# A change to a kernel

A Trainium2 kernel in raw Bass. Each change is traced through the code before it is run; then its result is given, and at the end why.

## The inputs

From the reference program:

~~~python
D_MODEL = 2048
BATCH = 1
SEQ = 256
DEPTH = 1
HEAD_DIM = 64
N_HEADS_TOTAL = D_MODEL // HEAD_DIM
N_HEADS_A = N_HEADS_TOTAL // 4
N_KV_A = N_HEADS_A // 4
N_HEADS_B = N_HEADS_TOTAL // 4
N_HEADS_C = N_HEADS_TOTAL // 2
BLOCK = 128
WINDOW_A = 128
DILATED_PAIRS = ((128, 1), (512, 4), (2048, 16))
N_BUCKETS = 32
T5_MAX_DIST = 2048
D_FF = 256 * (-(-(8 * D_MODEL // 3) // 256))
CONV_WIDTH = 3
EPS = 1e-6
NEG_INF = -1e30
A_Q = N_HEADS_A * HEAD_DIM
A_KV = N_KV_A * HEAD_DIM
B_W = N_HEADS_B * HEAD_DIM
C_W = N_HEADS_C * HEAD_DIM
IN_WIDTH = A_Q + 2 * A_KV + 3 * B_W + 3 * C_W
MIX_WIDTH = A_Q + B_W + C_W
DEPTH_2 = 2
GRID_W = 64
CTX_LEN = 256
N_MIXERS = 2
N_POOL_LAYERS = (DEPTH_2 + N_MIXERS - 1) // N_MIXERS
N_MLA_LAYERS = DEPTH_2 // N_MIXERS
POOL_WIDTH = D_MODEL
POOL_GROUPS = 4
POOL_GROUP_DIM = POOL_WIDTH // POOL_GROUPS
POOL_WINDOWS = (2, 4, 8, 16)
MLA_HEADS = 16
Q_LORA_RANK = 512
KV_LORA_RANK = 512
QK_NOPE_DIM = 128
QK_ROPE_DIM = 64
V_HEAD_DIM = 128
def setup_inputs(seed=0):
    out = dict(first_inputs(seed))
    for name, value in second_inputs(seed + 1).items():
        if name != "x":
            out[name + "_2"] = value
    return out
def setup_inputs(seed=0):
    import zlib
    import numpy as np
    out = dict(_drawn_inputs(seed))
    spreads = {}
    factors = {'a_q_gain': 6.169,
     'a_k_gain': 7.846,
     'a_sinks': 40.955,
     'c_q_gain': 4.794,
     'c_k_gain': 5.183,
     'mix_out_gain': 3.412,
     'ffn_norm': 4.783,
     'conv_b': 4.823,
     'ada_b_2': 35.284,
     'pool_b_grp_2': 64.0,
     'mla_q_norm_2': 34.713,
     'ctx_2': 2.82,
     'pre_norm_2': 5.004,
     'post_norm_2': 8.0,
     'pool_scale_2': 8.0,
     'mla_kv_norm_2': 8.0}
    for name, (base, spread) in spreads.items():
        noise = np.random.default_rng([zlib.crc32(name.encode()), seed]).standard_normal(out[name].shape)
        drawn = base * np.exp(spread * noise) if base else spread * noise
        out[name] = __import__('jax').numpy.asarray(drawn.astype(out[name].dtype))
    for name, factor in factors.items():
        out[name] = (out[name] * factor).astype(out[name].dtype)
    return out
~~~

## The kernel

This version passes the check below. Parts that the changes do not touch are left out, as marked.

~~~python
import math
from contextlib import ExitStack
import numpy as np
import concourse.bass as bass
from concourse import mybir
F32 = mybir.dt.float32
F32R = mybir.dt.float32r
ALU = mybir.AluOpType
ACT = mybir.ActivationFunctionType
AX_X = mybir.AxisListType.X
P = 128
KIB = 1024
D = 2048
KT = D // P
SEQ = 256
TT = SEQ // P
NT = 2 * TT
HD = 64
HEADS_A, KV_A, HEADS_B, HEADS_C = 8, 2, 8, 16
IN_W = 5376
# ... lines 21 to 25 left out
D_FF = 5632
FT = D_FF // P
N_UP = D_FF // 512
# ... lines 29 to 31 left out
NEG = -1e30
W = 512
W_IN = 448
RING = 4
CK_T = 2
CH = KT // CK_T
PAIR = 2
FREE = 1
Q_RANK, KV_RANK, NOPE, ROPE, VD, MLA_H = 512, 512, 128, 64, 128, 16
# ... lines 41 to 44 left out
POOL_G, POOL_WINDOWS = 4, (2, 4, 8, 16)
# ... lines 46 to 48 left out
def turn_order(n_weights, ada_after):
# ... lines 50 to 84 stand in the diff
    n = 0
# ... lines 86 to 88 left out
def place(order, j):
    return order.index((False, j)) if (False, j) in order else len(order)
# ... lines 91 to 125 left out
    before = np.where(i[:, None] < i[None, :], 0.0, NEG)
# ... lines 127 to 149 left out
        self.rows = self.means = self.scaled_rows = self.groups = self.shifts = 0
class Norm:
    def __init__(self, sig, src, xn, stats, hi, lo, nk, scale, shift=None, tmp=None, own_means=False):
# ... lines 153 to 164 left out
            sig.means += 1
# ... lines 166 to 172 stand in the diff
        base = (nc.sbuf_base + 31) // 32 * 32
        fence_bytes = nc.sbuf_bytes_remaining - 64
        ctx.enter_context(nc.sbuf_tensor("fence", [P, fence_bytes // 4], F32))
        end = base + fence_bytes
# ... lines 177 to 193 left out
        ident, negones = ident2[:, 0:P], ident2[:, P:2 * P]
        cols = keep("cols", [P, VEC_TILES * P])
        adat = keep("adat", [P, 2, 3 * KT, 2])
        csil = keep("csil", [P, 2, KT])
        ada_acc = keep("ada_acc", [P, PAIR, 2, W])
# ... lines 199 to 208 left out
        h_hi = pl("h_hi", [P, KT, SEQ], F32R)
        h_lo = pl("h_lo", [P, KT, SEQ], F32R)
# ... lines 211 to 239 left out
        g_hi = pl("g_hi", [P, FT, SEQ], F32R)
        g_lo = pl("g_lo", [P, FT, SEQ], F32R)
        ustage = pl("ustage", [P, 2, TT, W])
        conv = [ustage[:, w, :, :].rearrange("p a (b n) -> p (a b) n", n=SEQ) for w in range(2)]
        product = conv[0]
        pl = at(0)
        h4_hi = pl("h4_hi", [P, KT, NT * P], F32R)
        h4_lo = pl("h4_lo", [P, KT, NT * P], F32R)
# ... lines 248 to 256 left out
        y_hi = at(0)("y_hi", [P, KT, NT * P], F32R)
        y_lo = at(32)("y_lo", [P, KT, NT * P], F32R)
# ... lines 259 to 305 left out
        ps = ctx.enter_context(nc.psum_tensor("ps", [P, 8, W], F32))
# ... lines 307 to 315 left out
        lo_split = sem("lo_split")
        chunks_used = sem("chunks_used")
# ... lines 318 to 323 left out
        ada_added, ada_turned, ada_taken = sem("ada_added"), sem("ada_turned"), sem("ada_taken")
# ... lines 325 to 333 left out
        attn_added, ffn_added = sem("attn_added"), sem("ffn_added")
        u_staged = [sem("gate_staged"), sem("up_staged")]
        u_turned = [sem("gate_turned"), sem("up_turned")]
        taps = [sem("gate_taps"), sem("up_taps")]
        tap2 = [sem("gate_tap2"), sem("up_tap2")]
        gate_silu, gated, g_hi_done, g_lo_done = sem("gate_silu"), sem("gated"), sem("g_hi_done"), sem("g_lo_done")
# ... lines 340 to 343 left out
        MIX = [(AQ, HEADS_A * HD, 0), (CQ, HEADS_C * HD, 1024), (BQ, HEADS_B * HD, 512)]
# ... lines 345 to 347 left out
        def load_panel(sp, c, slot0, w, col0, width, nk=KT):
            for j in range(nk // CK_T):
                load_chunk(sp, c + j, (slot0 + j) % RING, w[j * CK_T * P:(j + 1) * CK_T * P, bass.ds(col0, width)], width)
# ... lines 351 to 358 left out
        def his(act, first, i, step, a, b):
            for j in range(a, b):
                c = first + j
                if isinstance(i, int) and c + i * step >= N_CHUNKS:
                    continue
                if not is_ada(c):
                    split_hi(act, i * step + c, c % RING, i * (step // RING) + c // RING, ada_behind(c))
# ... lines 366 to 383 left out
        def los(dve, first, i, step, a, b, ada0=0, ada_step=0, slot=None):
            for j in range(a, b):
                c = first + j
                if isinstance(i, int) and c + i * step >= N_CHUNKS:
                    continue
                if is_ada(c):
                    m = STREAM[c][1]
                    n = i * ada_step + ada0 + m // CH
                    ada_chunk(dve, i * step + c, c % RING, i * (step // RING) + c // RING, n, m % CH,
                              m // CH % PAIR if slot is None else slot, n + 1 if slot is None else n + 2)
                else:
                    split_lo(dve, i * step + c, c % RING)
        def by_tokens(pe, c, slot, a_hi, a_lo, kt0, outs, width, first, last, ada=0):
# ... lines 397 to 403 left out
        def by_channels(pe, c, slot, a_hi, a_lo, kt0, bank0, first, last, ada=0):
# ... lines 405 to 410 left out
            mm.then_inc(chunks_used, 1 + ada)
        def panel_by_tokens(pe, first, i, order, j0, a_hi, a_lo, outs, width, nk=KT, before=None):
            n = nk // CK_T
            for j in range(n):
                if before is not None:
# ... lines 416 to 434 stand in the diff
            return RING + n
# ... lines 436 to 454 left out
        TURN_BANKS = 4
# ... lines 456 to 539 left out
        u_ready, pooled, pt_hi_done, pt_lo_done, grouped, gate_silu4, y_gated = (
            sem(n) for n in ("u_ready", "pooled", "pt_hi_done", "pt_lo_done", "grouped", "gate_silu4", "y_gated"))
        y_hi_done, y_lo_done = sem("y_hi_done"), sem("y_lo_done")
        yout_taken = [sem("yout_taken"), sem("yout2_taken")]
        diag_ready = [sem("diag_ready"), sem("diag2_ready")]
# ... lines 545 to 578 left out
        def _(sp):
            sp.dma_start(xres[:, :, :], t["x"][0].rearrange("(t p) d -> p t d", p=P)).then_inc(x_loaded, 16)
            def load_turn(first, i, order, weights, ada=None):
                for at, (of_ada, m) in enumerate(order):
                    c = first + at
                    if of_ada:
                        layer, col0 = ada
                        src, width = t["ada_w_2"][layer][m % CH * CK_T * P:(m % CH + 1) * CK_T * P,
                                                         bass.ds(col0 + m // CH * W, W)], W
                    else:
                        src, width = weights(m)
                    load_chunk(sp, i * len(order) + c, c % RING, src, width)
# ... lines 591 to 597 stand in the diff
              .then_inc(bias_loaded, 16)
# ... lines 599 to 611 stand in the diff
                    return rows(t["pool_w_in_2"][0], m, g * W, W)
                if m - CH in (4, 5):
                    r = (m - CH - 4) * CK_T * P
# ... lines 615 to 623 stand in the diff
                load_panel(sp, i * 4 + C_HEADS, 0, t["mla_w_uq_2"][0], i * 2 * QH, 2 * QH, RT)
# ... lines 625 to 627 left out
            sp.wait_ge(yout_added[1], TT)
            sp.dma_start(out[0].rearrange("(t p) d -> p t d", p=P), xres[:, :, :]).then_inc(out_stored, 16)
            sp.wait_ge(out_stored, 16)
        @block.gpsimd
        def _(pool):
# ... lines 633 to 638 stand in the diff
                    n = i * IN_PANELS + q
                    some = bass.ds(n * PANEL_HEADS, PANEL_HEADS)
                    pool.wait_ge(heads_squared, TT * (n + 1) + FREE)
# ... lines 642 to 657 left out
# ... lines 658 to 664 stand in the diff
                _, mean, root = y_stats[m]
# ... lines 666 to 672 left out
        def _(act):
# ... lines 674 to 694 left out
            for to, e, n in ((0, 0, HEADS_A), (HEADS_A, 1, HEADS_C)):
# ... lines 696 to 701 stand in the diff
                    his(act, C_IN, i, step, at + RING + (3 if q else 0), end + RING)
                    act.wait_ge(chunks_used, i * step + used(C_IN + end))
                    act.activation(proj[:, :, bass.ds((i * IN_PANELS + q) * W_IN, W_IN)], ps[:, 2 * (q % 2):2 * (q % 2) + 2, 0:W_IN],
                                   ACT.Copy).then_inc(proj_taken, 1)
                    n = i * IN_PANELS + q
                    act.wait_ge(proj_taken, n + PAIR + 1)
                    for tt in range(TT):
                        act.wait_ge(heads_squared, TT * n + tt + FREE)
                        for h in range(PANEL_HEADS):
                            ins = act.activation(squares[:, tt, h * HD:(h + 1) * HD], proj[:, tt, bass.ds(n * W_IN + h * HD, HD)],
                                                 ACT.Square, accum_out=hss[:, tt, bass.ds(n * PANEL_HEADS + h, 1)])
# ... lines 713 to 718 stand in the diff
# ... lines 719 to 762 left out
            for m in range(HEADS_B):
                act.wait_ge(b_exponent, m + PAIR + 1)
                act.activation(b_w[:, m, :], b_z[:, m, :], ACT.Exp).then_inc(b_weights, 1)
                if m == 1:
                    mix_squares(0, HEADS_A)
# ... lines 768 to 780 stand in the diff
                for m in range(4):
                    ch = i * 4 + which * FT + m
                    ins = act.activation(conv[which][:, m, :], turned_u(m), ACT.Identity,
# ... lines 784 to 814 stand in the diff
# ... lines 815 to 838 left out
            for k in range(KT):
                act.wait_ge(y_gated, FREE + k + 1)
                act.activation(y_hi[:, k, :], y[:, k, :], ACT.Copy).then_inc(y_hi_done, 1)
            act.wait_ge(y_lo_done, KT)
            act.dma_start(ctx_res[:, :, :], t["ctx_2"][0].rearrange("(t p) d -> p t d", p=P)).then_inc(ctx_again, 16)
# ... lines 844 to 852 stand in the diff
                act.wait_ge(yout_taken[m], PAIR + D // W)
# ... lines 854 to 922 left out
        def _(dve):
# ... lines 924 to 944 left out
# ... lines 945 to 958 stand in the diff
# ... lines 959 to 1035 left out
            mix_mean((2,))
# ... lines 1037 to 1057 stand in the diff
                    vec = V_CONV[2 - back]
                    for m in range(4):
                        ch = i * 4 + which * FT + m
                        ins = dve.scalar_tensor_tensor(conv[which][:, m, back:SEQ], turned_u(m)[:, 0:SEQ - back],
                                                       cols[:, bass.ds(ch + vec[0] * P + vec[1], 1)], conv[which][:, m, back:SEQ],
# ... lines 1063 to 1087 stand in the diff
                mid = place(order, DOWN_TURN) + 1 + RING
                end = place(order, n) + RING
# ... lines 1090 to 1092 left out
                take_ada(dve, i * 2 + ADA_DOWN, 0, 5)
# ... lines 1094 to 1099 stand in the diff
                dve.tensor_tensor(v, v, cols_of(V_ADA_B[layer], 3 * KT).unsqueeze(2).to_broadcast([P, 3 * KT, 2]), ALU.add)\
                   .then_inc(ada_biased, 1)
                dve.wait_ge(ada_biased, layer + 1)
                for s in range(2):
                    dve.scalar_tensor_tensor(hscale[:, s, :], adat[:, layer, KT:2 * KT, s], 1.0, cols_of(pre, KT),
                                             ALU.add, ALU.mult).then_inc(scales_ready, 1)
# ... lines 1106 to 1129 left out
            norm_shift_lo(dve, n_pool)
# ... lines 1131 to 1141 stand in the diff
                ins.then_inc(pt_lo_done, 1)
                split(place_of(CH + 2) + RING, place_of(CH + 6) + RING)
                dve.wait_ge(chunks_used, i * step + used(C_POOL + place_of(CH + 5) + 1))
                for m in range(4):
                    ch = n * 4 + m
                    ins = dve.tensor_scalar(y[:, bass.ds(ch, 1), :].rearrange("p a b -> p (a b)"), ps[:, m, :],
                                            cols[:, bass.ds(ch + V_POOL_B[0] * P + V_POOL_B[1], 1)],
# ... lines 1149 to 1156 stand in the diff
                    v = y[:, bass.ds(n * 4 + m, 1), :].rearrange("p a b -> p (a b)")
                    dve.wait_ge(gate_silu4, n * 4 + m + 1)
                    dve.tensor_tensor(v, v, gsilu[m % 2], ALU.mult).then_inc(y_gated, 1)
# ... lines 1160 to 1162 left out
            for k in range(KT):
                dve.wait_ge(y_hi_done, k + 1)
# ... lines 1165 to 1171 stand in the diff
            dve.wait_ge(scales_ready, 4)
# ... lines 1173 to 1290 left out
        def _(pe):
# ... lines 1292 to 1296 left out
            for v in range(VEC_TILES):
                mm = pe.transpose(ps[:, v // 4, (v % 4) * P:(v % 4 + 1) * P], vec_rows[:, v, :], ident)
            mm.then_inc(vecs_turned, 1)
            pe.wait_ge(table_loaded, 32)
            pe.wait_ge(consts_set, 4)
# ... lines 1302 to 1318 stand in the diff
                for i in range(TT):
                    mm = pe.transpose(ps[:, h.slot, i * P:(i + 1) * P], stage[:, h.slot, i, :, :].rearrange("p a b -> p (a b)"), ident)
                mm.then_inc(qk_turned, 1)
# ... lines 1322 to 1360 left out
            def stick_sum(m):
# ... lines 1362 to 1365 left out
                pe.matmul(ps[:, bank, P:2 * P], negones, b_w[:, m, 2 * P:3 * P], start=False, stop=True).then_inc(b_summed, 1)
# ... lines 1367 to 1369 left out
            for m in range(HEADS_B):
# ... lines 1371 to 1386 stand in the diff
                pe.wait_ge(taps[1 - which], FREE + i * 2 + 2 * which)
                for m in range(4):
# ... lines 1389 to 1406 stand in the diff
                def ada_before(j):
                    if j < n and j * CK_T % 4 == 0:
                        pe.wait_ge(g_lo_done, FREE + j * CK_T // 4 + 1)
# ... lines 1410 to 1440 stand in the diff
                for m in range(4):
                    for s in range(2):
                        for k in range(TT):
                            mm = pe.matmul(ps[:, m, s * SEQ:(s + 1) * SEQ], u[:, TT * s + k, m * P:(m + 1) * P],
# ... lines 1445 to 1449 left out
                pe.wait_ge(pt_lo_done, FREE + n + 1)
                for j in range(4, 6):
                    chunk(j, pt_hi, pt_lo, CK_T * (j - 4), 0, j == 4, j == 5)
# ... lines 1453 to 1470 stand in the diff
                    pe.wait_ge(diag_ready[m], s + 1)
                    if s:
                        pe.wait_ge(gate_rows_ready[m], s)
# ... lines 1474 to 1479 stand in the diff
            for n in range(3):
# ... lines 1481 to 1594 left out
    consts = {name: nc.inline_tensor(a, name=f"const_{name}").ap() for name, a in shape_constants().items()}
# ... lines 1596 to 1599 left out
~~~

## The check

Each version is built for the chip and then run in the instruction-level simulator with its race detector on. The run must end, and the outputs must be finite and agree with the reference within bounds. A version can fail by a data race, a semaphore race, a deadlock, NaN or inf, wrong values, a read of memory that it has not written, or a refusal by the build. The simulator fills memory that was never written with NaN and refuses most reads of bytes that still belong to an earlier tile.

## Change 1, to the kernel above

~~~diff
--- before.py
+++ after.py
@@ -50,35 +50,41 @@
     return [c for j in range(n_weights)
             for c in [(False, j)] + [(True, m) for m, after in enumerate(ada_after) if after == j]]
 def evenly(n_weights, n_ada):
-    return [RING + m * (n_weights - RING - 2) // (n_ada - 1) for m in range(n_ada)]
+    return [RING + m * (n_weights - RING - 2) // n_ada for m in range(n_ada)]
 IN_PANELS = 4
+UP_PAIRS = 2
 POOL_W = 2 * CH + RT // CK_T
-POOL_ADA = [4, 4, 5, 5, 5, 6, 6, 6] + [j for j in range(7, 15) for _ in range(2)]
-IN_ORDER = turn_order(IN_PANELS * CH, evenly(IN_PANELS * CH, 2 * CH))
-OUT_ORDER = turn_order(2 * CH, evenly(2 * CH, CH))
-UP_ORDER = turn_order(2 * CH, [])
+POOL_ADA = [RING + 3 * m // 4 for m in range(2 * CH)]
+IN_ORDER = turn_order(IN_PANELS * CH, evenly(IN_PANELS * CH, CH))
+UP_ORDER = turn_order(2 * UP_PAIRS * CH, evenly(2 * UP_PAIRS * CH, CH))
 DOWN_ORDER = turn_order(2 * FT // CK_T, evenly(2 * FT // CK_T, 2 * CH))
 POOL_ORDER = turn_order(2 * POOL_W, POOL_ADA + [POOL_W + j for j in POOL_ADA])
+POOL_OUT_ORDER = turn_order(2 * CH, evenly(2 * CH, 2 * CH))
+PANEL_ORDER = turn_order(CH, [])
 PLAIN_ORDER = turn_order(2 * CH, [])
 HEADS_ORDER = turn_order(2 * RT // CK_T, [])
+IN_TURNS, UP_TURNS = IN_W // W_IN // IN_PANELS, (N_UP - 1) // UP_PAIRS
 C_IN = 0
-C_OUT = C_IN + IN_W // W_IN // IN_PANELS * len(IN_ORDER)
-C_UP = C_OUT + D // W // 2 * len(OUT_ORDER)
-C_DOWN = C_UP + D_FF // W * len(UP_ORDER)
+C_OUT = C_IN + IN_TURNS * len(IN_ORDER)
+C_UP = C_OUT + D // W * CH
+C_UP_LOOP = C_UP + CH
+C_UP_LAST = C_UP_LOOP + UP_TURNS * len(UP_ORDER)
+C_DOWN = C_UP_LAST + CH
 C_POOL = C_DOWN + D // W // 2 * len(DOWN_ORDER)
 C_POOL_OUT = C_POOL + POOL_G // 2 * len(POOL_ORDER)
-C_MLA = C_POOL_OUT + (D // W) * CH
+C_MLA = C_POOL_OUT + D // W // 2 * len(POOL_OUT_ORDER)
 C_HEADS = C_MLA + (MLA_W // W_IN) * CH
 C_MLA_OUT = C_HEADS + (MLA_H // 2) * 4
 N_CHUNKS = C_MLA_OUT + (D // W) * CH
 ADA_PANELS = 3 * D // W
-ADA_OUT = 2 * IN_W // W_IN // IN_PANELS
-ADA_DOWN = ADA_OUT + D // W // 2
-ADA_POOL = 2 * ADA_PANELS - 3 * POOL_G
-assert ADA_DOWN + D // W == ADA_POOL == ADA_PANELS
-STREAM = ((IN_ORDER * (IN_W // W_IN // IN_PANELS)) + OUT_ORDER * (D // W // 2) + UP_ORDER * (D_FF // W)
-          + DOWN_ORDER * (D // W // 2) + POOL_ORDER * (POOL_G // 2))
-IN_TURN, OUT_TURN, DOWN_TURN = 19, 2 * CH - 1, 25
+ADA_UP = IN_TURNS
+ADA_DOWN = ADA_UP + UP_TURNS
+ADA_POOL = ADA_DOWN + D // W
+ADA_POOL_OUT = ADA_POOL + 2 * POOL_G
+assert ADA_POOL == ADA_PANELS and ADA_POOL_OUT + D // W == 2 * ADA_PANELS
+STREAM = (IN_ORDER * IN_TURNS + PLAIN_ORDER * (D // W // 2) + PANEL_ORDER + UP_ORDER * UP_TURNS + PANEL_ORDER
+          + DOWN_ORDER * (D // W // 2) + POOL_ORDER * (POOL_G // 2) + POOL_OUT_ORDER * (D // W // 2))
+IN_TURN, UP_TURN, DOWN_TURN, POOL_OUT_TURN = IN_PANELS * CH - 1, 2 * UP_PAIRS * CH - 1, 25, 2 * CH - 1
 def is_ada(c):
     return c < len(STREAM) and STREAM[c][0]
 def ada_behind(c):
@@ -166,7 +172,7 @@
         sig.scaled_rows += self.nt
         sig.groups += self.groups
         sig.shifts += self.groups if shift else 0
-def two_block_kernel(nc, t, out, consts):
+def two_block_kernel(nc, t, out, consts, STOP=99):
     ctx = ExitStack()
     with ctx:
         sem = lambda name: ctx.enter_context(nc.semaphore(name))
@@ -416,19 +422,21 @@
                     before(j0 + j)
                 at = first + place(order, j0 + j)
                 by_tokens(pe, i * len(order) + at, at % RING, a_hi, a_lo, CK_T * j, outs, width, j == 0, j == n - 1, ada_behind(at))
-        def turn_ada(pe, n, a, bank, col0=0):
+        def turn_ada(pe, n, slots, bank):
             pe.wait_ge(ada_taken, n + FREE)
-            for q in range(W // P):
-                for v in range(2):
-                    acc = ada_acc[:, a, v, q * P:(q + 1) * P]
-                    at = col0 + 2 * q + v
-                    mm = pe.matmul(ps[:, bank, at:at + 1], acc, negones[:, 0:1], start=True, stop=True)
-            mm.then_inc(ada_turned, 1)
-        def take_ada(dve, n, layer, bank, col0=0):
-            dve.wait_ge(ada_turned, n + PAIR + 1)
-            dve.tensor_scalar(adat[:, layer, bass.ds((n - layer * ADA_PANELS) * 4, 4), :],
-                              ps[:, bank, col0:col0 + 8].rearrange("p (a b) -> p a b", b=2), -1.0, None, ALU.mult)\
-               .then_inc(ada_taken, 1)
+            for m, a in enumerate(slots):
+                for q in range(W // P):
+                    for v in range(2):
+                        acc = ada_acc[:, a, v, q * P:(q + 1) * P]
+                        at = (m * W // P + q) * 2 + v
+                        mm = pe.matmul(ps[:, bank, at:at + 1], acc, negones[:, 0:1], start=True, stop=True)
+            mm.then_inc(ada_turned, len(slots))
+        def take_ada(dve, n, layer, bank, count=1):
+            dve.wait_ge(ada_turned, n + count + PAIR)
+            w = count * W // P
+            dve.tensor_scalar(adat[:, layer, bass.ds((n - layer * ADA_PANELS) * 4, w), :],
+                              ps[:, bank, 0:2 * w].rearrange("p (a b) -> p a b", b=2), -1.0, None, ALU.mult)\
+               .then_inc(ada_taken, count)
         def pair(half):
             return [(i, PAIR * half + i) for i in range(TT)]
         def used(n):
@@ -591,7 +599,7 @@
             def rows(w, j, col0, width):
                 return w[j * CK_T * P:(j + 1) * CK_T * P, bass.ds(col0, width)], width
             def first_panels(i):
-                load_turn(C_IN, i, IN_ORDER, lambda j: rows(t["w_in"][0], j % CH, (i * IN_PANELS + j // CH) * W_IN, W_IN), (0, i * 2 * W))
+                load_turn(C_IN, i, IN_ORDER, lambda j: rows(t["w_in"][0], j % CH, (i * IN_PANELS + j // CH) * W_IN, W_IN), (0, i * W))
             first_panels(0)
             sp.wait_ge(bias_stored, 2 * 16)
             sp.dma_start(bias[:, :, :], bass.AP(bias_rows.tensor, P - 1, [[3 * P - 1, P], [3 * P * P, N_TAB], [1, SEQ]]))\
@@ -599,13 +607,21 @@
             with sp.Fori(1, IN_W // W_IN // IN_PANELS) as i:
                 first_panels(i)
             with sp.Fori(0, D // W // 2) as i:
-                load_turn(C_OUT, i, OUT_ORDER, lambda j: rows(t["w_out"][0], j % CH, i * 2 * W + j // CH * W, W), (0, (i + ADA_OUT) * W))
-            with sp.Fori(0, D_FF // W) as i:
-                load_turn(C_UP, i, UP_ORDER, lambda j: rows(t["w_up"][0], j % CH, i * W + j // CH * D_FF, W))
+                load_turn(C_OUT, i, PLAIN_ORDER, lambda j: rows(t["w_out"][0], j % CH, i * 2 * W + j // CH * W, W))
+            if STOP <= 2:
+                return
+            load_panel(sp, C_UP, 0, t["w_up"][0], 0, W)
+            with sp.Fori(0, UP_TURNS) as i:
+                load_turn(C_UP_LOOP, i, UP_ORDER,
+                          lambda j: rows(t["w_up"][0], j % CH, (i * UP_PAIRS + (j // CH + 1) // 2) * W + (1 - j // CH % 2) * D_FF, W),
+                          (0, (i + ADA_UP) * W))
+            load_panel(sp, C_UP_LAST, 0, t["w_up"][0], 2 * D_FF - W, W)
             n = FT // CK_T
             with sp.Fori(0, D // W // 2) as i:
                 load_turn(C_DOWN, i, DOWN_ORDER, lambda j: rows(t["w_down"][0], j % n, i * 2 * W + j // n * W, W),
                           (0, (i * 2 + ADA_DOWN) * W))
+            if STOP <= 3:
+                return
             def pool_weights(i, j):
                 g, m = i * 2 + j // POOL_W, j % POOL_W
                 if m < CH:
@@ -615,9 +631,10 @@
                     return t["pool_w_grp_2"][0, bass.ds(g, 1), r:r + CK_T * P, :].rearrange("g c d -> (g c) d"), W
                 return rows(t["pool_w_in_2"][0], m - CH - 2 * (m - CH > 5), g * W + D, W)
             with sp.Fori(0, POOL_G // 2) as i:
-                load_turn(C_POOL, i, POOL_ORDER, lambda j: pool_weights(i, j), (1, i * 6 * W))
-            with sp.Fori(0, D // W) as i:
-                load_panel(sp, i * CH + C_POOL_OUT, 0, t["pool_w_out_2"][0], i * W, W)
+                load_turn(C_POOL, i, POOL_ORDER, lambda j: pool_weights(i, j), (1, i * 4 * W))
+            with sp.Fori(0, D // W // 2) as i:
+                load_turn(C_POOL_OUT, i, POOL_OUT_ORDER, lambda j: rows(t["pool_w_out_2"][0], j % CH, i * 2 * W + j // CH * W, W),
+                          (1, (i * 2 + ADA_POOL_OUT - ADA_PANELS) * W))
             with sp.Fori(0, MLA_W // W_IN) as i:
                 load_panel(sp, i * CH + C_MLA, 0, t["mla_w_in_2"][0], i * W_IN, W_IN)
             with sp.Fori(0, MLA_H // 2) as i:
@@ -633,6 +650,8 @@
             pool.memset(vec_rows[:, :, :], 0.0).then_inc(vecs_cleared, 1)
             pool.wait_ge(consts_set, 4)
             norm_root(pool, n_first)
+            if STOP <= 1:
+                return
             by_head = lambda c: c[:, :].rearrange("p (t h) -> p t h", t=TT)
             with pool.Fori(0, IN_W // W_IN // IN_PANELS) as i:
                 for q in range(IN_PANELS):
@@ -658,7 +677,11 @@
             for m, sl in enumerate((slice(0, 2 * TT), slice(2 * TT, 3 * TT))):
                 pool.wait_ge(m_mean, m + 1)
                 pool.tensor_tensor(n_mix.rstd[:, sl], n_mix.ms[:, sl], halves[:, sl], ALU.pow).then_inc(m_root, 1)
+            if STOP <= 2:
+                return
             norm_root(pool, n_ffn)
+            if STOP <= 4:
+                return
             norm_root(pool, n_pool)
             def yout_roots(m):
                 pool.wait_ge(yout_mean[m], 1)
@@ -696,6 +719,8 @@
                 act.dma_start(bias_rows[to:to + n, :, :], ext[0:n, e, :].unsqueeze(1).to_broadcast([n, P, 3 * P]))\
                    .then_inc(bias_stored, 16)
             norm_hi(act, n_first)
+            if STOP <= 0:
+                return
             with act.Fori(0, IN_W // W_IN // IN_PANELS) as i:
                 for q in range(IN_PANELS):
                     step, at, end = len(IN_ORDER), place(IN_ORDER, q * CH), place(IN_ORDER, (q + 1) * CH)
@@ -713,6 +738,8 @@
                         ins.then_inc(heads_squared, 1)
                         if tt == 0 and q < IN_PANELS - 1:
                             his(act, C_IN, i, step, end + RING, end + RING + 3)
+            if STOP <= 1:
+                return
             def turned(h):
                 act.wait_ge(qk_turned, h.n + PAIR + 1)
                 act.wait_ge(scored, h.n + 1)
@@ -768,13 +795,17 @@
                     mix_squares(1, N_SOFT)
             mix_squares(2, N_HEADS)
             norm_hi(act, n_mix)
+            if STOP <= 2:
+                return
             with act.Fori(0, D // W // 2) as i:
-                his(act, C_OUT, i, len(OUT_ORDER), RING, RING + len(OUT_ORDER))
+                his(act, C_OUT, i, 2 * CH, RING, RING + 2 * CH)
             norm_squares(act, n_ffn, lambda e, i: e.wait_ge(attn_added, PAIR + D // W))
             norm_hi(act, n_ffn)
-            def stage_u(i, which):
-                act.wait_ge(chunks_used, i * 2 * CH + used(C_UP + (1 + which) * CH))
-                act.wait_ge(g_lo_done, FREE + i) if which == 0 else act.wait_ge(gated, FREE + i)
+            if STOP <= 3:
+                return
+            def stage_u(n, which, used_chunks):
+                act.wait_ge(chunks_used, used_chunks)
+                act.wait_ge(g_lo_done, FREE + n) if which == 0 else act.wait_ge(gated, FREE + n)
                 act.activation(ustage[:, which, :, :], ps[:, 2 * which:2 * which + 2, :], ACT.Copy).then_inc(u_staged[which], 1)
             def tap_two(i, which):
                 act.wait_ge(u_turned[which], i + 1)
@@ -784,31 +815,36 @@
                                          scale=cols[:, bass.ds(ch + V_CONV[2][0] * P + V_CONV[2][1], 1)],
                                          bias=cols[:, bass.ds(ch + V_CONV_B[0] * P + V_CONV_B[1], 1)])
                 ins.then_inc(tap2[which], 1)
-            def up_and_gate(i, first, last):
-                step = 2 * CH
-                his(act, first, i, step, RING, RING + 2)
-                tap_two(i, 0)
-                his(act, first, i, step, RING + 2, CH + RING)
-                act.wait_ge(taps[0], FREE + i * 2 + 2)
+            def up_and_gate(n, first, i, order, j0, last):
+                step = len(order)
+                ahead = lambda j: place(order, j0 + j) + RING
+                done = lambda j: i * step + used(first + place(order, j0 + j))
+                his(act, first, i, step, ahead(0), ahead(2))
+                tap_two(n, 0)
+                his(act, first, i, step, ahead(2), ahead(CH))
+                act.wait_ge(taps[0], FREE + n * 2 + 2)
                 act.activation(conv[0], conv[0], ACT.Silu).then_inc(gate_silu, 1)
-                stage_u(i, 1)
+                stage_u(n, 1, done(CH))
                 if not last:
-                    his(act, first, i, step, CH + RING, CH + RING + 2)
-                tap_two(i, 1)
+                    his(act, first, i, step, ahead(CH), ahead(CH + 2))
+                tap_two(n, 1)
                 if not last:
-                    his(act, first, i, step, CH + RING + 2, CH + RING + 5)
-                act.wait_ge(gated, FREE + i + 1)
-                act.activation(g_hi[:, bass.ds(i * 4, 4), :], product[:, :, :], ACT.Copy).then_inc(g_hi_done, 1)
+                    his(act, first, i, step, ahead(CH + 2), ahead(CH + 5))
+                act.wait_ge(gated, FREE + n + 1)
+                act.activation(g_hi[:, bass.ds(n * 4, 4), :], product[:, :, :], ACT.Copy).then_inc(g_hi_done, 1)
                 if not last:
-                    his(act, first, i, step, CH + RING + 5, 2 * CH + RING)
-                    stage_u(i + 1, 0)
+                    his(act, first, i, step, ahead(CH + 5), ahead(2 * CH))
+                    stage_u(n + 1, 0, done(2 * CH))
             his(act, C_UP, 0, 0, RING, CH + RING)
-            stage_u(0, 0)
-            with act.Fori(0, N_UP - 1) as i:
-                up_and_gate(i, C_UP + CH, False)
-            up_and_gate(N_UP - 1, C_UP + CH, True)
+            stage_u(0, 0, used(C_UP + CH))
+            with act.Fori(0, UP_TURNS) as i:
+                for e in range(UP_PAIRS):
+                    up_and_gate(i * UP_PAIRS + e, C_UP_LOOP, i, UP_ORDER, e * 2 * CH, False)
+            up_and_gate(N_UP - 1, C_UP_LAST, 0, PANEL_ORDER, 0, True)
             with act.Fori(0, D // W // 2) as i:
                 his(act, C_DOWN, i, len(DOWN_ORDER), RING, RING + len(DOWN_ORDER))
+            if STOP <= 4:
+                return
             act.wait_ge(ffn_added, PAIR + D // W)
             act.dma_start(ctx_in[:, :, :], t["ctx_2"][0].rearrange("(t p) d -> p t d", p=P)).then_inc(ctx_loaded, 16)
             act.dma_start(poolm[:, :, :, :], consts["pool"]).then_inc(poolm_loaded, 16)
@@ -844,9 +880,11 @@
             act.sem_inc(yout_taken[0], PAIR)
             act.sem_inc(yout_taken[1], PAIR)
             with act.Fori(0, D // W // 2) as i:
+                step = len(POOL_OUT_ORDER)
                 for half in range(2):
-                    his(act, C_POOL_OUT + half * CH, i, 2 * CH, RING, RING + CH)
-                    act.wait_ge(chunks_used, i * 2 * CH + used(C_POOL_OUT + (half + 1) * CH))
+                    at, end = (place(POOL_OUT_ORDER, (half + m) * CH) for m in range(2))
+                    his(act, C_POOL_OUT, i, step, at + RING, end + RING)
+                    act.wait_ge(chunks_used, i * step + used(C_POOL_OUT + end))
                     act.activation(yout[:, :, bass.ds(i * 2 * W + half * W, W)], ps[:, 4 * half:4 * half + 4, :], ACT.Copy)\
                        .then_inc(yout_taken[0], 1)
             def yout_squares(m):
@@ -945,14 +983,15 @@
             norm_apply(dve, n_first)
             los(dve, C_IN, 0, 0, 0, RING)
             norm_lo(dve, n_first)
+            if STOP <= 0:
+                return
             dve.wait_ge(c_silu, 1)
             with dve.Fori(0, IN_W // W_IN // IN_PANELS) as i:
                 order = IN_ORDER
-                mid = place(order, IN_TURN) + 1 + RING
-                los(dve, C_IN, i, len(order), RING, mid, 0, 2)
-                take_ada(dve, i * 2, 0, 5)
-                los(dve, C_IN, i, len(order), mid, len(order) + RING, 0, 2)
-                take_ada(dve, i * 2 + 1, 0, 5)
+                los(dve, C_IN, i, len(order), RING, len(order) + RING, 0, 1, 0)
+                take_ada(dve, i, 0, 5)
+            if STOP <= 1:
+                return
             dve.wait_ge(heads_root, IN_W // W_IN)
             for c0, n in ((AQ, HEADS_A + KV_A), (CQ, 2 * HEADS_C)):
                 for i in range(TT):
@@ -1037,21 +1076,21 @@
             dve.wait_ge(m_root, 2)
             mix_scale(2)
             norm_lo(dve, n_mix)
+            if STOP <= 2:
+                return
             def add_panel(done, c, half, col0):
                 dve.wait_ge(chunks_used, c)
                 v = xres[:, :, bass.ds(col0, W)]
                 dve.tensor_tensor(v, ps[:, 2 * half:2 * half + 2, :], v, ALU.add).then_inc(done, 1)
             with dve.Fori(0, D // W // 2) as i:
-                order = OUT_ORDER
                 for half in range(2):
-                    at, end = place(order, half * CH), place(order, (half + 1) * CH)
-                    los(dve, C_OUT, i, len(order), at + RING, end + RING, ADA_OUT, 1, 1)
-                    if half:
-                        take_ada(dve, i + ADA_OUT, 0, 5)
-                    add_panel(attn_added, i * len(order) + used(C_OUT + end), half, i * 2 * W + half * W)
+                    los(dve, C_OUT, i, 2 * CH, half * CH + RING, (half + 1) * CH + RING)
+                    add_panel(attn_added, i * 2 * CH + used(C_OUT + (half + 1) * CH), half, i * 2 * W + half * W)
             norm_mean(dve, n_ffn)
             norm_apply(dve, n_ffn)
             norm_lo(dve, n_ffn)
+            if STOP <= 3:
+                return
             def older_taps(i, which):
                 dve.wait_ge(tap2[which], i + 1)
                 for back in (1, 2):
@@ -1063,25 +1102,28 @@
                                                        ALU.mult, ALU.add)
                     ins.then_inc(taps[which], 1)
                     dve.wait_ge(taps[which], FREE + i * 2 + back)
-            def up_and_gate(i, first, last):
-                step = 2 * CH
-                los(dve, first, i, step, RING, RING + 2)
-                older_taps(i, 0)
-                los(dve, first, i, step, RING + 2, CH + RING + (0 if last else 2))
-                older_taps(i, 1)
-                dve.wait_ge(gate_silu, i + 1)
+            def up_and_gate(n, first, i, order, j0, last):
+                ahead = lambda j: place(order, j0 + j) + RING
+                split = lambda a, b: los(dve, first, i, len(order), a, b, ADA_UP, 1, 1)
+                split(ahead(0), ahead(2))
+                older_taps(n, 0)
+                split(ahead(2), ahead(CH) if last else ahead(CH + 2))
+                older_taps(n, 1)
+                dve.wait_ge(gate_silu, n + 1)
                 dve.tensor_tensor(product[:, :, :], conv[0], conv[1], ALU.mult).then_inc(gated, 1)
                 if not last:
-                    los(dve, first, i, step, CH + RING + 2, CH + RING + 4)
-                dve.wait_ge(g_hi_done, FREE + i + 1)
-                dve.tensor_tensor(g_lo[:, bass.ds(i * 4, 4), :], product[:, :, :], g_hi[:, bass.ds(i * 4, 4), :].bitcast(F32),
+                    split(ahead(CH + 2), ahead(CH + 4))
+                dve.wait_ge(g_hi_done, FREE + n + 1)
+                dve.tensor_tensor(g_lo[:, bass.ds(n * 4, 4), :], product[:, :, :], g_hi[:, bass.ds(n * 4, 4), :].bitcast(F32),
                                   ALU.subtract).then_inc(g_lo_done, 1)
                 if not last:
-                    los(dve, first, i, step, CH + RING + 4, 2 * CH + RING)
+                    split(ahead(CH + 4), ahead(2 * CH))
             los(dve, C_UP, 0, 0, RING, CH + RING)
-            with dve.Fori(0, N_UP - 1) as i:
-                up_and_gate(i, C_UP + CH, False)
-            up_and_gate(N_UP - 1, C_UP + CH, True)
+            with dve.Fori(0, UP_TURNS) as i:
+                for e in range(UP_PAIRS):
+                    up_and_gate(i * UP_PAIRS + e, C_UP_LOOP, i, UP_ORDER, e * 2 * CH, False)
+                take_ada(dve, i + ADA_UP, 0, 5)
+            up_and_gate(N_UP - 1, C_UP_LAST, 0, PANEL_ORDER, 0, True)
             n = FT // CK_T
             with dve.Fori(0, D // W // 2) as i:
                 order = DOWN_ORDER
@@ -1094,6 +1136,8 @@
                 los(dve, C_DOWN, i, len(order), mid, len(order) + RING, ADA_DOWN, 2)
                 take_ada(dve, i * 2 + ADA_DOWN + 1, 0, 5)
                 add_panel(ffn_added, i * len(order) + used(C_DOWN + len(order)), 1, i * 2 * W + W)
+            if STOP <= 4:
+                return
             def scales(layer, pre):
                 v = adat[:, layer, :, :]
                 dve.wait_ge(ada_taken, FREE + (layer + 1) * ADA_PANELS)
@@ -1131,11 +1175,9 @@
             def pool_group(i, e):
                 step, n = len(POOL_ORDER), i * 2 + e
                 place_of = lambda j: place(POOL_ORDER, e * POOL_W + j)
-                split = lambda a, b: los(dve, C_POOL, i, step, a, b, ADA_POOL, 6)
-                ada0 = i * 6 + ADA_POOL + 3 * e
-                split(place_of(0) + RING, place_of(CH) + 1)
-                take_ada(dve, ada0, 1, 4)
-                split(place_of(CH) + 1, place_of(CH + 2) + RING)
+                split = lambda a, b: los(dve, C_POOL, i, step, a, b, ADA_POOL, 4)
+                ada0 = i * 4 + ADA_POOL + 2 * e
+                split(place_of(0) + RING, place_of(CH + 2) + RING)
                 for m in range(4):
                     dve.wait_ge(pt_hi_done, n * 4 + m + 1)
                     ins = dve.tensor_tensor(pt_lo[:, m, :], ps[:, m, :], pt_hi[:, m, :].bitcast(F32), ALU.subtract)
@@ -1149,8 +1191,7 @@
                                             cols[:, bass.ds(ch + V_POOL_S[0] * P + V_POOL_S[1], 1)], ALU.add, ALU.mult)
                 ins.then_inc(grouped, 1)
                 split(place_of(CH + 6) + RING, place_of(POOL_W) + 2)
-                take_ada(dve, ada0 + 1, 1, 0, 0)
-                take_ada(dve, ada0 + 2, 1, 0, 8)
+                take_ada(dve, ada0, 1, 0, PAIR)
                 split(place_of(POOL_W) + 2, place_of(POOL_W) + RING)
                 dve.wait_ge(grouped, FREE + n + 1)
                 for m in range(4):
@@ -1165,7 +1206,10 @@
                 dve.tensor_tensor(y_lo[:, k, :], y[:, k, :], y_hi[:, k, :].bitcast(F32), ALU.subtract).then_inc(y_lo_done, 1)
             gate_diagonals(0, 0, V_POST0, 2)
             with dve.Fori(0, D // W // 2) as i:
-                los(dve, C_POOL_OUT, i, 2 * CH, RING, RING + 2 * CH)
+                step = len(POOL_OUT_ORDER)
+                los(dve, C_POOL_OUT, i, step, RING, step + 2, ADA_POOL_OUT, 2)
+                take_ada(dve, i * 2 + ADA_POOL_OUT, 1, 0, PAIR)
+                los(dve, C_POOL_OUT, i, step, step + 2, step + RING)
             dve.wait_ge(ctx_again, 16)
             yout_join(0, [xres[:, i, :] for i in range(TT)] + [ctx_res[:, i, :] for i in range(TT)])
             scales(1, V_PRE1)
@@ -1302,17 +1346,20 @@
             pe.matmul(ps[0:HEADS_A, 2, 0:384], table[:, 0:HEADS_A], onehot[:, 0, :], start=True, stop=True)
             pe.matmul(ps[0:HEADS_C, 3, 0:384], table[:, HEADS_A:N_TAB], onehot[:, 1, :], start=True, stop=True).then_inc(ext_done, 1)
             norm_turn(pe, n_first)
+            if STOP <= 0:
+                return
             pe.wait_ge(ext_ready, 2)
             pe.wait_ge(n_first.lo_done, n_first.all_groups)
             with pe.Fori(0, IN_W // W_IN // IN_PANELS) as i:
                 def ada_before(j):
-                    for m, at in enumerate((IN_TURN, IN_PANELS * CH - 1)):
-                        if j == at:
-                            pe.wait_ge(lo_split, i * len(IN_ORDER) + C_IN + IN_ORDER.index((True, m * CH + CH - 1)) + RING + 1)
-                            turn_ada(pe, i * 2 + m, m, 5)
+                    if j == IN_TURN:
+                        pe.wait_ge(lo_split, i * len(IN_ORDER) + C_IN + IN_ORDER.index((True, CH - 1)) + RING + 1)
+                        turn_ada(pe, i, (0,), 5)
                 for q in range(IN_PANELS):
                     pe.wait_ge(proj_taken, i * IN_PANELS + q + 1)
                     panel_by_tokens(pe, C_IN, i, IN_ORDER, q * CH, h_hi, h_lo, pair(q % 2), W_IN, before=ada_before)
+            if STOP <= 1:
+                return
             def turn_qk(h):
                 pe.wait_ge(staged, h.n * 2 + 2)
                 pe.wait_ge(qk_ready, h.n + 1)
@@ -1371,16 +1418,16 @@
                 pe.wait_ge(b_weights, m + 1)
                 head_out(head(N_SOFT + m), b_w[:, m, :])
             norm_turn(pe, n_mix)
+            if STOP <= 2:
+                return
             pe.wait_ge(n_mix.lo_done, n_mix.all_groups)
             with pe.Fori(0, D // W // 2) as i:
-                def ada_before(j):
-                    if j == OUT_TURN:
-                        pe.wait_ge(lo_split, i * len(OUT_ORDER) + C_OUT + OUT_ORDER.index((True, CH - 1)) + RING + 1)
-                        turn_ada(pe, i + ADA_OUT, 1, 5)
                 for half in range(2):
                     pe.wait_ge(attn_added, i * 2 + half + 1)
-                    panel_by_tokens(pe, C_OUT, i, OUT_ORDER, half * CH, h_hi, h_lo, pair(half), W, before=ada_before)
+                    panel_by_tokens(pe, C_OUT, i, PLAIN_ORDER, half * CH, h_hi, h_lo, pair(half), W)
             norm_turn(pe, n_ffn)
+            if STOP <= 3:
+                return
             pe.wait_ge(n_ffn.lo_done, n_ffn.all_groups)
             def turn_u(i, which):
                 pe.wait_ge(u_staged[which], FREE + i + 1)
@@ -1389,18 +1436,26 @@
                     for tok in range(TT):
                         mm = pe.transpose(turned_u(m)[:, tok * P:(tok + 1) * P], ustage[:, which, tok, m * P:(m + 1) * P], ident)
                 mm.then_inc(u_turned[which], 1)
-            def gate_panel(i, first, j0, before=None):
-                pe.wait_ge(u_staged[0], FREE + i)
-                panel_by_tokens(pe, first, i - j0 // CH, UP_ORDER, j0, h_hi, h_lo, pair(0), W, before=before)
-            def up_panel(i):
-                pe.wait_ge(u_staged[1], FREE + i)
-                panel_by_tokens(pe, C_UP + CH, i, UP_ORDER, 0, h_hi, h_lo, pair(1), W,
-                                before=lambda j: turn_u(i, 0) if j == 2 else None)
-            gate_panel(0, C_UP, 0)
-            with pe.Fori(0, N_UP - 1) as i:
-                up_panel(i)
-                gate_panel(i + 1, C_UP + CH, CH, lambda j: turn_u(i, 1) if j == CH + 2 else None)
-            up_panel(N_UP - 1)
+            def gate_panel(n, first, i, order, j0, before=None):
+                pe.wait_ge(u_staged[0], FREE + n)
+                panel_by_tokens(pe, first, i, order, j0, h_hi, h_lo, pair(0), W, before=before)
+            def up_panel(n, first, i, order, j0):
+                pe.wait_ge(u_staged[1], FREE + n)
+                panel_by_tokens(pe, first, i, order, j0, h_hi, h_lo, pair(1), W,
+                                before=lambda j: turn_u(n, 0) if j == j0 + 2 else None)
+            gate_panel(0, C_UP, 0, PANEL_ORDER, 0)
+            with pe.Fori(0, UP_TURNS) as i:
+                for e in range(UP_PAIRS):
+                    n, j0 = i * UP_PAIRS + e, e * 2 * CH
+                    def before(j):
+                        if j == j0 + CH + 2:
+                            turn_u(n, 1)
+                        if j == UP_TURN:
+                            pe.wait_ge(lo_split, i * len(UP_ORDER) + C_UP_LOOP + UP_ORDER.index((True, CH - 1)) + RING + 1)
+                            turn_ada(pe, i + ADA_UP, (1,), 5)
+                    up_panel(n, C_UP_LOOP, i, UP_ORDER, j0)
+                    gate_panel(n + 1, C_UP_LOOP, i, UP_ORDER, j0 + CH, before)
+            up_panel(N_UP - 1, C_UP_LAST, 0, PANEL_ORDER, 0)
             turn_u(N_UP - 1, 1)
             n = FT // CK_T
             with pe.Fori(0, D // W // 2) as i:
@@ -1410,31 +1465,26 @@
                     for m, at in enumerate((DOWN_TURN, 2 * n - 1)):
                         if j == at:
                             pe.wait_ge(lo_split, i * len(DOWN_ORDER) + C_DOWN + DOWN_ORDER.index((True, m * CH + CH - 1)) + RING + 1)
-                            turn_ada(pe, i * 2 + ADA_DOWN + m, m, 5)
+                            turn_ada(pe, i * 2 + ADA_DOWN + m, (m,), 5)
                 for half in range(2):
                     pe.wait_ge(ffn_added, i * 2 + half + 1)
                     panel_by_tokens(pe, C_DOWN, i, DOWN_ORDER, half * n, g_hi, g_lo, pair(half), W, FT, before=ada_before)
+            if STOP <= 4:
+                return
             norm_turn(pe, n_pool)
             pe.wait_ge(n_pool.lo_done, n_pool.all_groups)
             pe.wait_ge(poolm_loaded, 16)
             streams = [(i, i) for i in range(NT)]
             def pool_group(i, e):
                 n, step = i * 2 + e, len(POOL_ORDER)
-                ada0 = i * 6 + ADA_POOL + 3 * e
-                def ada_done(m):
-                    pe.wait_ge(lo_split, i * step + C_POOL + POOL_ORDER.index((True, (3 * e + m) * CH + CH - 1)) + RING + 1)
-                def before(j):
-                    if j == e * POOL_W + CH - 1:
-                        ada_done(0)
-                        pe.wait_ge(y_gated, FREE + n * 4)
-                        turn_ada(pe, ada0, 3 * e % PAIR, 4)
+                ada0 = i * 4 + ADA_POOL + 2 * e
                 pe.wait_ge(grouped, FREE + n)
                 pe.wait_ge(ada_taken, FREE + ada0)
-                panel_by_tokens(pe, C_POOL, i, POOL_ORDER, e * POOL_W, h4_hi, h4_lo, streams, W, before=before)
+                panel_by_tokens(pe, C_POOL, i, POOL_ORDER, e * POOL_W, h4_hi, h4_lo, streams, W)
                 def chunk(j, *a):
                     at = C_POOL + place(POOL_ORDER, e * POOL_W + CH + j)
                     by_channels(pe, i * step + at, at % RING, *a, ada_behind(at))
-                pe.wait_ge(ada_taken, FREE + ada0 + 1)
+                pe.wait_ge(y_gated, FREE + n * 4)
                 for j in range(2):
                     chunk(j, h4_hi, h4_lo, CK_T * j, 4, j == 0, False)
                 pe.wait_ge(u_ready, n + 1)
@@ -1453,18 +1503,26 @@
                 for j in range(6, 10):
                     if j == 9:
                         pe.wait_ge(grouped, FREE + n + 1)
-                        for m in (1, 2):
-                            ada_done(m)
-                            turn_ada(pe, ada0 + m, (3 * e + m) % PAIR, 0, 8 * (m - 1))
+                        pe.wait_ge(lo_split, i * step + C_POOL + POOL_ORDER.index((True, (2 * e + 2) * CH - 1)) + RING + 1)
+                        turn_ada(pe, ada0, range(PAIR), 0)
                     chunk(j, h4_hi, h4_lo, CK_T * (j - 2), 4, False, j == 9)
             with pe.Fori(0, POOL_G // 2) as i:
                 for e in range(2):
                     pool_group(i, e)
             pe.wait_ge(y_lo_done, KT)
             with pe.Fori(0, D // W // 2) as i:
+                step = len(POOL_OUT_ORDER)
+                def ada_before(j):
+                    if j == POOL_OUT_TURN:
+                        pe.wait_ge(lo_split, i * step + C_POOL_OUT + POOL_OUT_ORDER.index((True, 2 * CH - 1)) + RING + 1)
+                        pe.wait_ge(yout_taken[0], PAIR + i * 2 + 1)
+                        turn_ada(pe, i * 2 + ADA_POOL_OUT, range(PAIR), 0)
                 for half in range(2):
                     pe.wait_ge(yout_taken[0], i * 2 + half + 1)
-                    panel_by_tokens(pe, C_POOL_OUT, i, PLAIN_ORDER, half * CH, y_hi, y_lo, [(n, 4 * half + n) for n in range(NT)], W)
+                    if half == 0:
+                        pe.wait_ge(ada_taken, FREE + i * 2 + ADA_POOL_OUT)
+                    panel_by_tokens(pe, C_POOL_OUT, i, POOL_OUT_ORDER, half * CH, y_hi, y_lo, [(n, 4 * half + n) for n in range(NT)], W,
+                                    before=ada_before)
             def spread_rows(m):
                 pe.wait_ge(yout_taken[m], PAIR + D // W)
                 for s, v in enumerate(SPREAD[m]):
@@ -1474,6 +1532,7 @@
                     for q in range(4):
                         mm = pe.matmul(ps[:, q, :], negones, v[:, q * W:(q + 1) * W], start=True, stop=True)
                     mm.then_inc(rows_spread[m], 1)
+            pe.wait_ge(ada_taken, FREE + 2 * ADA_PANELS)
             spread_rows(0)
             norm_turn(pe, n_mla)
             pe.wait_ge(n_mla.lo_done, n_mla.all_groups)
~~~

### Trace

1. Diff in order.
- `evenly` divides by `n_ada`, the orders and `C_*`/`ADA_*` constants are rebuilt, OUT loses its ada chunks, and UP and POOL_OUT gain them.
- `STOP=99` adds early returns.
- `turn_ada`/`take_ada` take several slots or a count; PSUM banks 5 and 0, semaphores `ada_turned` and `ada_taken`.
- sp: new column offsets, UP as panel + loop + panel.
- act: `stage_u`, `up_and_gate` and the POOL_OUT loop are re-indexed.
- dve: IN, OUT, UP, pool and POOL_OUT splits change, with new `take_ada` calls.
- pe: the matching turns and waits; the bank 4 turn and its `ada_taken` wait leave the pool group.

2. Constants. IN_W/W_IN is 12, so IN_TURNS = 3; N_UP = 11, so UP_TURNS = 5. ADA_UP = 3, ADA_DOWN = 8, ADA_POOL = 12, ADA_POOL_OUT = 20, and 20 + 4 = 24, so the assert holds. Order lengths are IN 40, UP 40, DOWN 60, POOL 68 (POOL_W = 18) and POOL_OUT 32, all multiples of RING = 4, so `c % RING` holds in every loop. `STOP=99` is above every threshold, so no return fires.

3. Are look-ahead positions ever misread as ada? Every order with ada starts them after weight 4, at position 5 or later. The look-ahead covers next positions 0..3, all weights, and the phases with no ada start with weights too. Closed.

4. Loaded columns. UP: j//CH = 0,1,2,3 gives up 2i, gate 2i+1, up 2i+1, gate 2i+2. Panel C_UP is gate 0 and the last panel starts at 2*D_FF-W = D_FF+10*512, up 10. Ada columns: IN `i*W` 0..2, UP 3..7, DOWN 8..11; layer 1 pool `i*4*W` 0..7, POOL_OUT 8..11. Each panel appears once.

5. Accumulator slots. `take_ada` waits n+count+PAIR, so `ada_turned` reads n+3 after panel n is turned. IN slot 0, n = 2 waits 4: panel 1 turned. UP slot 1, n = 3 waits 5: panel 2 turned. DOWN n = 9 in slot 1 waits 10: panel 7 (the last UP user) gives 10. Pool n = 14 waits 15; turning 12 and 13 together gives 16. POOL_OUT n = 22 waits 23; turning 20 and 21 gives 24. The readers name the same slots: `(0,)`, `(1,)`, `(m,)`, `range(PAIR)`.

6. `turn_ada` columns: `(m * W // P + q) * 2 + v` runs 0..15 for two slots. `take_ada` has w = 8, reads 0:16 and writes `adat` blocks (n-12)*4, 8 wide, ending at 48 for n = 22. The shapes agree, and DVE reads one PSUM input, which the Trainium skill's PSUM page allows.

7. IN cycle. Ada follow weights 4,7,10,13,17,20,23,26; ada 7 is at position 34. PE waits for it before weight 31 (position 39), with positions through 38 used. DVE reaches 34 without weight 31, then needs 39 used for position 43, which PE supplies after turning. No cycle. DOWN: ada 7 is after weight 20, before turn 25; ada 15 is after weight 39, before 43.

8. UP cycle. ACT waits `gated` after `ahead(CH + 5)`, whose last position needs weight CH+4 used. DVE has split through `ahead(CH + 4)` = place+3 before waiting on `g_hi_done`, so PE can run CH+4. `ahead(CH + 2)` needs only weight CH+1 used, before PE's `turn_u(n, 1)`. Trip e = 1 repeats this with j0 = 16. The last panel uses PANEL_ORDER: positions 4..11, and `ahead(CH)` = 12. It closes.

9. UP bank 5. Panels use banks 0..3 via `pair`. Could the ada turn overlay `turned_u`? The turn precedes weight 31, and weight 30 (position 38) needed a DVE split that follows `older_taps(n, 1)`: `ahead(CH + 2)` is 37, so 37..39 come after the product. Reads of the old `turned_u` are thus ordered before the ada turn. The other side is `take_ada`, which runs after the split to position 43, while the next trip's `turn_u(n, 0)` at j = 2 waits only on `u_staged` and `taps`. If `turned_u` held bank 5, that pair would be unordered. Its definition is in omitted lines, so nothing printed shows an overlap.

10. Pool. Ada 15 follows weight 15 (4 + 45//4 = 15); the turn comes before weight 17. Before it PE waits `grouped` FREE+n+1, so bank 0's grouped product has been read. DVE splits to `place_of(POOL_W) + 2` exclusive; its last position needs P18-3 used, which is ada 15, credited with weight 15. The next group's bank 0 write waits `ada_taken` FREE+ada0, met by the count of 2. Bank 4 no longer holds ada; its new gate is `y_gated` FREE+4n, covering the previous group's four gated rows. For n = 0, `ada_taken` >= 13 covers the last bank 5 read.

11. POOL_OUT. Weight 13 is at 28, ada 15 at 29, weight 14 at 30, weight 15 at 31. DVE splits through 33, which needs 29 used, credited by weight 13. PE before weight 15 waits `yout_taken` >= PAIR+2i+1, so ACT has copied banks 0..3 of half 0, then writes bank 0 columns 0:16. For i = 1, half 0 waits `ada_taken` >= 23; two takes from 21 give exactly 23. After the loop PE waits 25 before `spread_rows(0)` writes banks 0..3. ACT's half 1 ends at 36 exclusive and needs weight 15 used, while PE's turn does not depend on it. This closes.

12. `adat` consumers. `scales(0, ...)` waits FREE+12, supplied by 3+5+4 panels; `scales(1, V_PRE1)` waits FREE+24 and stands after the POOL_OUT takes. OUT needs no ada now: chunk steps of 2*CH agree on sp, act, dve and pe.

13. Weighing. No printed line yields a cycle, a miscount or a wrong column. The riskiest new access is the UP ada turn in bank 5: its first side is closed by the lo split that weight 30 needs, and its second rests on the unseen banks of `turned_u`. In POOL_OUT, bank 0 is closed by `pe.wait_ge(ada_taken, FREE + i * 2 + ADA_POOL_OUT)`. The forecast is a pass, with a data race over bank 5 as the main alternative.

Verdict before the run: it passes the check (chance of passing: 66 in 100).

### Result

The version passed the check.

## Why change 1 passed

A near version failed with a data race:

~~~text
PsumBankConflict: PSUM bank conflict (core 0): PE WRITE(ps) and the earlier DVE READ(ps) both use PSUM bank 0, partitions 0-31, and nothing orders them: the earlier instruction is DVE instruction #1949 and engine PE is only synchronized with DVE instructions through #1946.
Prior Instruction I-9990 : DVE TensorScalarPtr out=[dt.float32@adat_55_set:R[DVE_tmp_9988][[192, 128], [1, 16]]] in=[dt.float32@ps_set:[[4096, 128], [1, 16]], -1] op0=AluOpType.mult reverse0=False op1=AluOpType.bypass reverse1=False apply_transpose=False is_tensor_scalar_addr=False is_scalar_tensor_tensor=False is_tensor_tensor_scan=False negate_second_output=False  update:S[ada_taken]+=2
[cut]
~~~

From that version to this one:

~~~diff
--- before.py
+++ after.py
@@ -1533,4 +1533,5 @@
                         mm = pe.matmul(ps[:, q, :], negones, v[:, q * W:(q + 1) * W], start=True, stop=True)
                     mm.then_inc(rows_spread[m], 1)
+            pe.wait_ge(ada_taken, FREE + 2 * ADA_PANELS)
             spread_rows(0)
             norm_turn(pe, n_mla)
~~~

The weakest place is the end of the POOL_OUT loop. There `turn_ada(pe, i * 2 + ADA_POOL_OUT, range(PAIR), 0)` puts two ada panels into columns 0 to 15 of PSUM bank 0, and DVE's `take_ada(dve, i * 2 + ADA_POOL_OUT, 1, 0, PAIR)` reads them. Inside the loop, trip 1 is held by `pe.wait_ge(ada_taken, FREE + i * 2 + ADA_POOL_OUT)`, which asks for 23. No further trip guards the last read, and `spread_rows(0)` writes banks 0 to 3 next. Its printed waits are on `yout_taken`, `diag_ready` and `gate_rows_ready`; the failed run shows that they do not cover this read.

The new `pe.wait_ge(ada_taken, FREE + 2 * ADA_PANELS)` asks for 1 + 24 = 25, reached only by that last take.

The near version differs by this line alone. Its message names a DVE `TensorScalarPtr` reading 16 PSUM columns, multiplying by -1 and adding 2 to `ada_taken`, which is the paired `take_ada`. PE was synchronized through #1946, the read is #1949. The PE writer is likely the first `spread_rows(0)` matmul, since the printed part of the message does not name it. The deciding rule, one bank and quadrant needing order between two engines, comes from the message and the PSUM page.

On a chip. No chip run of this version is shown, and a pass in the simulator leaves that open.

The trace in hindsight. The forecast was right. Step 11 decided it: it follows bank 0 through the loop and cites the wait for 25 before `spread_rows(0)`. One slip there: "two takes from 21 give exactly 23" is one `take_ada` with `count` 2, since the message prints `update:S[ada_taken]+=2`. The recounted positions, thresholds and column ranges in the other steps hold. Step 9 left the second side of bank 5 open because the banks of `turned_u` are not printed; the pass shows that the checker found no unordered pair there. Step 13 ranked bank 5 as the main risk and, for POOL_OUT, named only the wait inside the loop, although the demonstrated race lies after it.

To carry over. When a software-pipelined side task borrows a PSUM bank in a loop, check the last trip separately: the next phase's first write to that bank needs its own wait on the final read by the other engine, unless that read is already ordered before it.
